# SBUF pools shared across the up and down projections, with the down projection's loads and splits started early

A Trainium2 kernel in Tile, reviewed for correctness before it was run.

## The reference

~~~python
import jax
import jax.numpy as jnp
from jax import lax
import numpy as np
D_MODEL = 2048
BATCH = 1
SEQ = 512
DEPTH = 1
CHUNK = 64
Q_BLOCK = 128
SB_HEAD_DIM = 64
SB_WIDTH = D_MODEL // 2
SB_HEADS = SB_WIDTH // SB_HEAD_DIM
CONV_GROUP_DIM = 64
CONV_WIDTH = D_MODEL // 4
CONV_GROUPS = CONV_WIDTH // CONV_GROUP_DIM
CONV_KERNEL = 31
SG_HEAD_DIM = 128
SG_WIDTH = D_MODEL // 4
SG_HEADS = SG_WIDTH // SG_HEAD_DIM
SG_CHUNK = 128
D_MIX = SB_WIDTH + CONV_WIDTH + SG_WIDTH
D_IN_PROJ = 3 * SB_WIDTH + 2 * CONV_WIDTH + 2 * SG_WIDTH
D_FF = ((8 * D_MODEL // 3 + 255) // 256) * 256
FFN_CONV_KERNEL = 3
EPS = 1e-6
kernel_name = 'hybrid_sb_conformer_sgmlp_block'
def rms_norm(x, g):
    xf = x.astype(jnp.float32)
    y = xf * lax.rsqrt(jnp.mean(xf * xf, axis=-1, keepdims=True) + EPS)
    return (y * g.astype(jnp.float32)).astype(x.dtype)
def head_rms_norm(x, n_heads, g):
    shp = x.shape
    y = rms_norm(x.reshape(shp[:-1] + (n_heads, shp[-1] // n_heads)), g.reshape(n_heads, -1))
    return y.reshape(shp)
def group_layer_norm(x, g, b, n_groups):
    shp = x.shape
    xf = x.astype(jnp.float32).reshape(shp[:-1] + (n_groups, shp[-1] // n_groups))
    mu = jnp.mean(xf, axis=-1, keepdims=True)
    var = jnp.mean(jnp.square(xf - mu), axis=-1, keepdims=True)
    y = ((xf - mu) * lax.rsqrt(var + EPS)).reshape(shp)
    return (y * g.astype(jnp.float32) + b.astype(jnp.float32)).astype(x.dtype)
def causal_depthwise_conv(x, w, b):
    k, c = w.shape
    y = lax.conv_general_dilated(
        x, w[:, None, :].astype(x.dtype), window_strides=(1,), padding=[(k - 1, 0)],
        dimension_numbers=('NWC', 'WIO', 'NWC'), feature_group_count=c)
    return y + b.astype(x.dtype)
def stick_breaking_attention(q, k, v):
    s_len, dh = q.shape[1], q.shape[3]
    scale = dh ** -0.5
    outs = []
    for blk in range(s_len // Q_BLOCK):
        q0 = blk * Q_BLOCK
        kend = q0 + Q_BLOCK
        qb = q[:, q0:kend].astype(jnp.float32)
        kb = k[:, :kend].astype(jnp.float32)
        vb = v[:, :kend]
        z = jnp.einsum('bqhd,bkhd->bhqk', qb, kb) * scale
        t_idx = q0 + jnp.arange(Q_BLOCK)[:, None]
        s_idx = jnp.arange(kend)[None, :]
        causal = s_idx < t_idx
        log_beta = jax.nn.log_sigmoid(z)
        log_1m_beta = jnp.where(causal, jax.nn.log_sigmoid(-z), 0.0)
        suffix = lax.cumsum(log_1m_beta, axis=3, reverse=True) - log_1m_beta
        w = jnp.where(causal, jnp.exp(log_beta + suffix), 0.0)
        outs.append(jnp.einsum('bhqk,bkhd->bqhd', w.astype(vb.dtype), vb))
    return jnp.concatenate(outs, axis=1)
def conformer_conv(glu_in, conv_w, conv_b, ln_g, ln_b):
    a, gate = glu_in[..., :CONV_WIDTH], glu_in[..., CONV_WIDTH:]
    h = a * jax.nn.sigmoid(gate)
    h = causal_depthwise_conv(h, conv_w, conv_b)
    h = group_layer_norm(h, ln_g, ln_b, CONV_GROUPS)
    return jax.nn.silu(h)
def chunked_spatial_gating(uv, v_norm, w_s, b_s):
    bsz, s_len, _ = uv.shape
    uv = jax.nn.gelu(uv)
    u, v = uv[..., :SG_WIDTH], uv[..., SG_WIDTH:]
    v = head_rms_norm(v, SG_HEADS, v_norm)
    v = v.reshape(bsz, s_len // SG_CHUNK, SG_CHUNK, SG_HEADS, SG_HEAD_DIM)
    pos_chunk = jnp.arange(SG_CHUNK) // CHUNK
    allowed = pos_chunk[None, :] <= pos_chunk[:, None]
    w = jnp.where(allowed[None], w_s, 0.0).astype(v.dtype)
    mixed = jnp.einsum('hij,bnjhc->bnihc', w, v) + b_s.T.astype(v.dtype)[:, :, None]
    return u * mixed.reshape(bsz, s_len, SG_WIDTH)
def setup_inputs(seed: int = 0) -> dict:
    key = jax.random.key(seed)
    ks = jax.random.split(key, 19)
    f32 = jnp.float32
    def nrm(k, shape, scale):
        return jax.random.normal(k, shape, f32) * scale
    def gain(k, shape):
        return 1.0 + 0.02 * jax.random.normal(k, shape, f32)
    return {
        'x': nrm(ks[0], (BATCH, SEQ, D_MODEL), 1.0),
        'mix_norm': gain(ks[1], (DEPTH, D_MODEL)),
        'w_in': nrm(ks[2], (DEPTH, D_MODEL, D_IN_PROJ), D_MODEL ** -0.5),
        'conv_w': nrm(ks[3], (DEPTH, CONV_KERNEL, CONV_WIDTH), CONV_KERNEL ** -0.5),
        'conv_b': nrm(ks[4], (DEPTH, CONV_WIDTH), 0.02),
        'conv_ln_g': gain(ks[5], (DEPTH, CONV_WIDTH)),
        'conv_ln_b': nrm(ks[6], (DEPTH, CONV_WIDTH), 0.02),
        'sg_v_norm': gain(ks[7], (DEPTH, SG_WIDTH)),
        'sg_w': nrm(ks[8], (DEPTH, SG_HEADS, SG_CHUNK, SG_CHUNK), SG_CHUNK ** -0.5),
        'sg_b': gain(ks[9], (DEPTH, SG_HEADS, SG_CHUNK)),
        'merge_norm': gain(ks[10], (DEPTH, D_MIX)),
        'w_out': nrm(ks[11], (DEPTH, D_MIX, D_MODEL), D_MIX ** -0.5),
        'ffn_norm': gain(ks[12], (DEPTH, D_MODEL)),
        'w_gate': nrm(ks[13], (DEPTH, D_MODEL, D_FF), D_MODEL ** -0.5),
        'w_up': nrm(ks[14], (DEPTH, D_MODEL, D_FF), D_MODEL ** -0.5),
        'ffn_conv_w': nrm(ks[15], (DEPTH, FFN_CONV_KERNEL, D_FF), FFN_CONV_KERNEL ** -0.5),
        'ffn_conv_b': nrm(ks[16], (DEPTH, D_FF), 0.02),
        'w_down': nrm(ks[17], (DEPTH, D_FF, D_MODEL), D_FF ** -0.5),
        'final_norm': gain(ks[18], (D_MODEL,)),
    }
def reference(x, mix_norm, w_in, conv_w, conv_b, conv_ln_g, conv_ln_b, sg_v_norm, sg_w, sg_b,
              merge_norm, w_out, ffn_norm, w_gate, w_up, ffn_conv_w, ffn_conv_b, w_down, final_norm):
    bsz, s_len, _ = x.shape
    o_k = SB_WIDTH
    o_v = 2 * SB_WIDTH
    o_cv = 3 * SB_WIDTH
    o_sg = o_cv + 2 * CONV_WIDTH
    for l in range(DEPTH):
        h = rms_norm(x, mix_norm[l])
        proj = jnp.einsum('bsd,de->bse', h, w_in[l])
        q = proj[..., :o_k].reshape(bsz, s_len, SB_HEADS, SB_HEAD_DIM)
        k = proj[..., o_k:o_v].reshape(bsz, s_len, SB_HEADS, SB_HEAD_DIM)
        v = proj[..., o_v:o_cv].reshape(bsz, s_len, SB_HEADS, SB_HEAD_DIM)
        y_sb = stick_breaking_attention(q, k, v).reshape(bsz, s_len, SB_WIDTH)
        y_cv = conformer_conv(proj[..., o_cv:o_sg], conv_w[l], conv_b[l], conv_ln_g[l], conv_ln_b[l])
        y_sg = chunked_spatial_gating(proj[..., o_sg:], sg_v_norm[l], sg_w[l], sg_b[l])
        g = merge_norm[l]
        y = jnp.concatenate([
            head_rms_norm(y_sb, SB_HEADS, g[:SB_WIDTH]),
            head_rms_norm(y_cv, CONV_GROUPS, g[SB_WIDTH:SB_WIDTH + CONV_WIDTH]),
            head_rms_norm(y_sg, SG_HEADS, g[SB_WIDTH + CONV_WIDTH:]),
        ], axis=-1)
        x = x + jnp.einsum('bse,ed->bsd', y, w_out[l])
        h = rms_norm(x, ffn_norm[l])
        gate = causal_depthwise_conv(jnp.einsum('bsd,df->bsf', h, w_gate[l]), ffn_conv_w[l], ffn_conv_b[l])
        up = jnp.einsum('bsd,df->bsf', h, w_up[l])
        x = x + jnp.einsum('bsf,fd->bsd', jax.nn.silu(gate) * up, w_down[l])
    return rms_norm(x, final_norm)
_first_inputs = setup_inputs
def setup_inputs(seed=0):
    import zlib
    import numpy as np
    out = dict(_first_inputs(seed))
    spreads = {}
    factors = {'mix_norm': 2.936,
     'conv_b': 3.645,
     'conv_ln_g': 6.354,
     'conv_ln_b': 7.063,
     'sg_v_norm': 8.0,
     'sg_b': 8.0,
     'merge_norm': 3.748,
     'ffn_norm': 5.073,
     'ffn_conv_b': 7.139,
     'final_norm': 2.843}
    for name, (base, spread) in spreads.items():
        noise = np.random.default_rng([zlib.crc32(name.encode()), seed]).standard_normal(out[name].shape)
        drawn = base * np.exp(spread * noise) if base else spread * noise
        out[name] = jnp.asarray(drawn.astype(out[name].dtype))
    for name, factor in factors.items():
        out[name] = (out[name] * factor).astype(out[name].dtype)
    return out
_narrow_inputs = setup_inputs
def setup_inputs(seed=0):
    out = dict(_narrow_inputs(seed))
    wider = {'conv_ln_g': 4.73, 'conv_ln_b': 4.08, 'sg_v_norm': 6.24, 'sg_b': 7.52, 'final_norm': 3.2}
    for name, times in wider.items():
        mean = out[name].mean()
        out[name] = (mean + times * (out[name] - mean)).astype(out[name].dtype)
    return out
_drawn_inputs = setup_inputs
def setup_inputs(seed=0):
    import zlib
    import numpy as np
    out = dict(_drawn_inputs(seed))
    spreads = {}
    factors = {}
    for name, (base, spread) in spreads.items():
        noise = np.random.default_rng([zlib.crc32(name.encode()), seed]).standard_normal(out[name].shape)
        drawn = base * np.exp(spread * noise) if base else spread * noise
        out[name] = jnp.asarray(drawn.astype(out[name].dtype))
    for name, factor in factors.items():
        out[name] = (out[name] * factor).astype(out[name].dtype)
    return out
~~~

## The kernel before

This version passed the check below.

Parts that the change does not touch are left out, as marked.

~~~python
import math
from contextlib import ExitStack
import concourse.bass as bass
import concourse.tile as tile
from concourse import mybir
from concourse.masks import make_identity
from concourse._compat import with_exitstack
F32 = mybir.dt.float32
F32R = mybir.dt.float32r
AF = mybir.ActivationFunctionType
ALU = mybir.AluOpType
P = 128
S = 512
D = 2048
KT = D // P
NT = S // P
DFF = 5632
NF = DFF // P
SBW = 1024
O_K, O_V, O_CV, O_SG = 1024, 2048, 3072, 4096
CVW = 512
SGW = 512
TAPS = 31
EPS = 1e-6
SLACK = 1.0
GELU_C = math.sqrt(2.0 / math.pi)
class Issue:
    RATE = {"scalar": (0.2, 0.00083), "vector": (0.12, 0.00104), "gpsimd": (0.15, 0.0012)}
    OPS = {
# ... lines 30 to 56 left out
    def tick(self):
        self.now = self.clock
        while self.tasks:
            t = min(self.tasks, key=lambda t: (t[0], t[1]))
            if t[0] > self.clock:
                return
            self._step(t)
    def need(self, cond):
        while not cond():
            t = min(self.tasks, key=lambda t: (t[0], t[1]))
            self.clock = max(self.clock, t[0])
            self._step(t)
class _Engine:
    def __init__(self, issue, eng, name):
        self.issue, self.eng, self.name = issue, eng, name
    def __getattr__(self, op):
        f = getattr(self.eng, op)
        def call(*a, **k):
            out = k["out"] if "out" in k else a[0]
            n = 1
            for d in out.shape[1:]:
                n *= d
            fix, per = Issue.RATE[self.name]
            per = Issue.OPS.get((self.name, op), per)
            i = self.issue
            i.free[self.name] = max(i.free[self.name], i.now) + fix + per * n
            ins = f(*a, **k)
            if self.name == "scalar":
                i.tc.keep_in_program_order(ins)
            return i.free[self.name] - i.now + 0.1
        return call
@with_exitstack
def trunk_kernel(
    ctx: ExitStack,
    tc: tile.TileContext,
    x, mix_norm, w_in, conv_w, conv_b, conv_ln_g, conv_ln_b, sg_v_norm, sg_w, sg_b,
    merge_norm, w_out, ffn_norm, w_gate, w_up, ffn_conv_w, ffn_conv_b, w_down, final_norm,
    out,
):
    nc = tc.nc
    x, out = x[0], out[0]
    w_in, w_out, w_gate, w_up, w_down = w_in[0], w_out[0], w_gate[0], w_up[0], w_down[0]
    iss = Issue(tc)
    act_, vec, pool = iss.scalar, iss.vector, iss.gpsimd
    const = ctx.enter_context(tc.tile_pool(name="const", bufs=1))
    up_stage, mix_stage, gating_stage = ExitStack(), ExitStack(), ExitStack()
    act = up_stage.enter_context(tc.tile_pool(name="act", bufs=32))
    wp = mix_stage.enter_context(tc.tile_pool(name="wp", bufs=3))
    sb = gating_stage.enter_context(tc.tile_pool(name="sb", bufs=1))
    dram = ctx.enter_context(tc.tile_pool(name="dram", bufs=1, space=bass.MemoryType.DRAM))
    psum = ctx.enter_context(tc.tile_pool(name="psum", bufs=1, space=bass.MemoryType.PSUM))
    NS2K = 39
    def s2k(name, dt=F32):
        return sb.tile([P, S], dt, tag="s2k", bufs=NS2K, name=name)
    def mm(name):
        return psum.tile([P, S], F32, tag="mm", bufs=4, name=name)
    def zz(name):
        return psum.tile([P, S], F32, tag="zz", bufs=4, name=name)
    zfree = [4]
    def zget(name):
        while zfree[0] == 0:
            yield 0.3
        zfree[0] -= 1
        return zz(name)
    def zput():
        zfree[0] += 1
    def act_tile(name):
        return act.tile([P, S], F32R, tag="act", name=name)
    def matmul(o, lhsT, rhs, start, stop, f32=False):
        n = 1
        for d in rhs.shape[1:]:
            n *= d
        iss.pe(max(0.00042 * n * (4 if f32 else 1), 0.43 if f32 else 0.109))
        return nc.tensor.matmul(o, lhsT=lhsT, rhs=rhs, start=start, stop=stop, skip_group_check=True)
    def transpose(o, in_, identity):
        iss.pe(0.107)
# ... lines 133 to 137 left out
    ident = const.tile([P, P], F32, name="ident")
    make_identity(nc, ident)
    rows_m = const.tile([16, P], F32, name="rows_m")
    nc.scalar.dma_start(out=rows_m, in_=mix_norm[0].rearrange("(k p) -> k p", p=P))
    def columns(rows, n, name):
        ps = zz(f"ps_{name}")
        transpose(ps[:, 0:n], rows, ident[0:n, 0:n])
        t = const.tile([P, n], F32, name=name)
# ... lines 146 to 148 left out
    def gcol(i):
        return cols_m[:, i : i + 1] if i < 16 else cols_a[:, i - 16 : i - 15]
    ones_f = const.tile([P, P], F32, name="ones_f")
    pool.memset(ones_f, 1.0)
    neghalf = const.tile([P, 1], F32, name="neghalf")
    pool.memset(neghalf, -0.5)
    eps_t = const.tile([P, 1], F32, name="eps_t")
# ... lines 156 to 158 left out
    SB_KT = list(range(8))
    OUT_ORDER = list(range(8, 12)) + SB_KT + list(range(12, 16))
# ... lines 161 to 170 left out
    NG = NF // 4
    last_plan = len(plan)
    raws, halves = {}, {}
    wpos = [0]
    def w_load(i):
        if i < len(plan):
            src, k0, nk, c0, ncol = plan[i]
            raws[i] = wp.tile([P, nk, ncol], F32, tag="raw", bufs=3, name="w_raw")
            nc.sync.dma_start(
                out=raws[i],
                in_=src[k0 * P : (k0 + nk) * P, c0 : c0 + ncol].rearrange("(k p) c -> p k c", p=P),
            )
    def split(hi, lo, src, hi_eng=None, lo_eng=None):
        if hi_eng is None:
            act_.copy(hi, src)
        else:
            hi_eng.tensor_copy(hi, src)
        return (lo_eng or vec).tensor_tensor(out=lo, in0=src, in1=hi.bitcast(F32), op=ALU.subtract)
    def w_split(j):
        i, s = divmod(j, 2)
        if i >= len(plan):
            return
        nk, ncol = plan[i][2] // 2, plan[i][4]
        hi = wp.tile([P, nk, ncol], F32R, tag="whi", bufs=4, name="w_hi")
        lo = wp.tile([P, nk, ncol], F32R, tag="wlo", bufs=4, name="w_lo")
        iss.now -= 1.5
        split(hi, lo, raws[i][:, s * nk : (s + 1) * nk, :])
        iss.now += 1.5
        halves[j] = (hi, lo)
        if s == 1:
            del raws[i]
            w_load(i + 3)
    def w_next():
        j = wpos[0]
        wpos[0] += 1
        return halves.pop(j)
    def w_ahead():
        if wpos[0] + 2 < 2 * last_plan:
            w_split(wpos[0] + 2)
    def mm3(o, lh, ll, rh, rl, first, last):
        matmul(o, lh, rh, first, False)
        matmul(o, lh, rl, False, False)
        return matmul(o, ll, rh, False, last)
    def proj_t(h, hook=None):
        banks = [mm("pt") for _ in range(2)]
        for kt in range(KT):
# ... lines 217 to 230 left out
    def proj_n(h):
        banks = [mm("pn") for _ in range(2)]
        for kt in range(KT):
# ... lines 234 to 236 left out
            for tt in range(NT):
                ts_ = slice(tt * P, (tt + 1) * P)
                half = (tt % 2) * 256
                mm3(
                    banks[tt // 2][:, half : half + 256],
                    h[kt][0][:, ts_], h[kt][1][:, ts_], hi[:, kk, :], lo[:, kk, :],
                    kt == 0 and tt % 2 == 0, kt == KT - 1,
                )
                if tt == 1:
# ... lines 246 to 275 left out
    def token_stats(name, junk_tile):
        ssq = const.tile([P, NT, 4], F32, name=f"ssq_{name}")
        rs = const.tile([P, NT], F32, name=f"rstd_{name}")
# ... lines 279 to 287 left out
    def token_row(rs, name):
        ps = zz("ps_row")
        for tt in range(NT):
            dg = const.tile([P, P], F32, tag="diag", bufs=2, name="diag")
# ... lines 292 to 295 left out
        r = const.tile([P, S], F32, name=f"row_{name}")
# ... lines 297 to 313 left out
    for b in range(4):
        xblk.append([s2k(f"x_{b}_{tt}") for tt in range(NT)])
        for tt in range(NT):
            nc.sync.dma_start(out=xblk[b][tt], in_=x[tt * P : (tt + 1) * P, b * S : (b + 1) * S])
        if b < 3:
            w_load(b)
    rows_a = const.tile([48, P], F32, name="rows_a")
    for i, v in enumerate((merge_norm, ffn_norm)):
        nc.sync.dma_start(out=rows_a[16 * i : 16 * i + 16, :], in_=v[0].rearrange("(k p) -> k p", p=P))
    for i, v in enumerate((conv_b, conv_ln_g, conv_ln_b, sg_v_norm)):
        nc.sync.dma_start(out=rows_a[32 + 4 * i : 36 + 4 * i, :], in_=v[0].rearrange("(k p) -> k p", p=P))
    rows_c = const.tile([TAPS * 4, P], F32, name="rows_c")
    nc.sync.dma_start(out=rows_c, in_=conv_w[0].rearrange("k (c p) -> (k c) p", p=P))
    rows_f = [const.tile([2 * NF, P], F32, name=f"rows_f{i}") for i in range(2)]
    nc.sync.dma_start(out=rows_f[0], in_=ffn_conv_w[0, 0:2].rearrange("k (c p) -> (k c) p", p=P))
    nc.sync.dma_start(out=rows_f[1][0:NF, :], in_=ffn_conv_w[0, 2].rearrange("(c p) -> c p", p=P))
    nc.sync.dma_start(out=rows_f[1][NF : 2 * NF, :], in_=ffn_conv_b[0].rearrange("(c p) -> c p", p=P))
    sgb = const.tile([P, SGW], F32, name="sgb")
    nc.sync.dma_start(out=sgb, in_=sg_b[0].rearrange("h i -> (h i)").partition_broadcast(P))
    hT = load_transposed(xblk[0], 0, zz, 0)
    for j in range(3):
        w_split(j)
    def next_x(kt):
        if kt % 4 == 1 and kt < 12:
            hT.extend(load_transposed(xblk[kt // 4 + 1], kt // 4 + 1, zz, 0))
    cols_a, cols_c, cols_f = None, None, None
    def gains(kt):
        nonlocal cols_a, cols_c, cols_f
        if kt == 0:
            cols_a = columns(rows_a, 48, "cols_a")
            cols_c = columns(rows_c, TAPS * 4, "cols_c")
            cols_f = [columns(rows_f[i], 2 * NF, f"cols_f{i}") for i in range(2)]
    ones128 = const.tile([P, P], F32R, name="ones128")
    pool.tensor_scalar(out=ones128, in0=ones_f, scalar1=1.0 / 128, scalar2=0.0, op0=ALU.mult, op1=ALU.add)
# ... lines 348 to 351 left out
    ones64 = const.tile([P, P], F32R, name="ones64")
# ... lines 353 to 359 left out
    tri = const.tile([P, P], F32R, name="tri")
# ... lines 361 to 368 left out
    mask = const.tile([P, 3 * P], F32R, name="mask")
    pool_copy(mask, mask_f)
    ident_r = const.tile([P, P], F32R, name="ident_r")
    pool_copy(ident_r, ident)
    negones = const.tile([P, P], F32R, name="negones")
    pool.tensor_scalar(out=negones, in0=ones_f, scalar1=-1.0, scalar2=0.0, op0=ALU.mult, op1=ALU.add)
    rstd1, add1, fin1 = token_stats("x", lambda: s2k("junk"))
    row1 = [None]
    def stats_x():
        for tt in range(NT):
# ... lines 379 to 384 left out
    iss.spawn(stats_x())
    Yn = [None] * KT
    def col_sum(o, ones, t):
        hi, lo = s2k("cs_hi", F32R), s2k("cs_lo", F32R)
        yield split(hi, lo, t, hi_eng=vec) + SLACK
        matmul(o, ones, hi, True, False)
        matmul(o, ones, lo, False, True)
# ... lines 392 to 429 left out
    def conv_worker():
        for ct in range(4):
            while len(conv_in) <= ct:
                yield 1.0
            acc = yield from conv_tile(ct, conv_in[ct])
# ... lines 435 to 458 left out
    for half in range(2):
        banks = proj_t(hT, next_x if half == 0 else None)
        if half == 0:
            gains(0)
            iss.need(lambda: row1[0] is not None)
        a_sb, _ = by_row(banks, "cv_a")
        g_sb, w = by_row(proj_t(hT), "cv_g")
        iss.spawn(glu(a_sb, g_sb), w)
    def evac_v(banks):
        tiles = []
        for tt in range(NT):
            vf = sb.tile([P, 256], F32, tag="vf", bufs=2, name="vf")
            src = banks[tt // 2][:, (tt % 2) * 256 : (tt % 2) * 256 + 256]
            act_.activation(vf, src, AF.Copy, scale=rstd1[:, tt : tt + 1])
            v = sb.tile([P, 4, 2, 64], F32R, tag="v", bufs=8, name="v")
# ... lines 474 to 478 left out
    HALF = [(slice(0, 64), slice(64, 128)), (slice(64, 128), slice(0, 64))]
# ... lines 480 to 494 left out
    def stack_group(qf, kf, v):
        for hl in range(4):
            q = yield from stack_q(qf[hl // 2], hl % 2)
            k = yield from stack_k(kf[hl // 2], hl % 2)
            heads_in.append((q, k, v))
            while len(heads_in) > started[0] + 1:
                yield 1.0
    started, merged = [0], [0]
    SEGS = {"C": ((3, 0, 256), (2, 256, 256)), "B": ((1, 0, 128),), "A": ((0, 0, 0),)}
    REAL = {"C": slice(128, 512), "B": slice(0, 384), "A": slice(0, 512)}
    class Head:
        pass
    def scores(hd, bank):
# ... lines 508 to 513 left out
        c = REAL[bank].start
        matmul(z[:, c : c + 256], ident_r, mask[:, 0:256] if bank == "C" else mask[:, 128:384], False, False)
    def add_later(hd, bank, e):
        if bank == "C":
            o, prev, real = e[:, 384:512], e[:, 128:256], slice(256, 512)
        else:
            o, prev, real = e[:, 128:384], hd.sp["C"][:, 256:512], slice(0, 384)
        yield vec.tensor_tensor(out=o, in0=o, in1=prev, op=ALU.add)
        sh, sl = s2k("lt_hi", F32R), s2k("lt_lo", F32R)
        yield split(sh[:, real], sl[:, real], e[:, real]) + SLACK
        hd.later = (sh, sl)
        hd.summed.append(bank)
    def bank_chain(hd, bank):
# ... lines 527 to 542 left out
        yield w + SLACK
        while len(hd.summed) < "CBA".index(bank):
            yield 0.3
        for part in (sh, sl):
# ... lines 547 to 549 left out
        c, w, c0 = {"C": (256, 256, 0), "B": (128, 256, 256), "A": (128, 384, 0)}[bank]
        for part in (sh, sl) if bank == "C" else hd.later:
            matmul(z[:, c : c + w], negones, part[:, c0 : c0 + w], False, False)
        hd.sp[bank] = e
        if bank != "A":
            iss.spawn(add_later(hd, bank, e))
# ... lines 556 to 562 left out
        if bank == "C":
            pool.memset(wh[:, 0:P].bitcast(F32), 0.0)
            pool.memset(wl[:, 0:P].bitcast(F32), 0.0)
        yield split(wh[:, real], wl[:, real], wt[:, real], hi_eng=vec) + SLACK
        if bank == "C":
            hd.av = yield from zget("av")
        while hd.av is None:
            yield 0.3
        for pi, part in enumerate((wh, wl)):
            for n, (j, c, t0) in enumerate(segs):
                matmul(
                    hd.av[:, t0:S], hd.v[j][:, hd.h % 4].rearrange("p a d -> p (a d)"), part[:, c : c + S - t0],
                    bank == "C" and n == 0 and pi == 0, False,
                )
        hd.done += 1
# ... lines 578 to 593 left out
    def attention_worker():
        for h in range(16):
            while len(heads_in) <= h:
                yield 1.0
            started[0] += 1
            hd = Head()
            hd.h, (hd.q, hd.k, hd.v) = h, heads_in[h]
            hd.z, hd.sp, hd.exps, hd.done, hd.av, hd.summed = {}, {}, 0, 0, None, []
            for i, bank in enumerate("CBA"):
                iss.spawn(bank_chain(hd, bank), 1.4 * i)
            iss.spawn(merge_av(hd), 1.0)
            while hd.av is None:
                yield 0.3
    iss.spawn(attention_worker())
# ... lines 608 to 619 left out
    wst = const.tile([P, 4, P], F32, name="wst")
# ... lines 621 to 632 left out
    iss.spawn(gate_weights())
    mixed = [None] * 4
    def gate_v(half):
        st = sb.tile([P, NT, 2], F32, tag="sgst", bufs=2, name="sgst")
        for tt in range(NT):
            dst = vn[tt][:, 256 * half : 256 * half + 256]
            for i in range(2):
                junk = sb.tile([P, P], F32, tag="sgj", bufs=2, name="sgj")
# ... lines 641 to 643 left out
        for tt in range(NT):
            for i in range(2):
                sl = vn[tt][:, (2 * half + i) * P : (2 * half + i + 1) * P]
                w = vec.tensor_scalar(out=sl, in0=sl, scalar1=st[:, tt, i : i + 1], scalar2=None, op0=ALU.mult)
            yield w
        for h in (2 * half, 2 * half + 1):
# ... lines 650 to 655 left out
            Y = s2k("sg_y")
            w = vec.scalar_tensor_tensor(
                out=Y.rearrange("p (n i) -> p n i", n=NT), in0=mx.rearrange("p (n i) -> p n i", n=NT),
                scalar=gcol(60 + h), in1=sgb[:, None, h * P : (h + 1) * P].to_broadcast([P, NT, P]),
                op0=ALU.mult, op1=ALU.add,
            )
# ... lines 662 to 664 left out
    def gate_u(half, u):
        for i in range(2):
            h = 2 * half + i
            while mixed[h] is None:
                yield 0.3
            yield vec.tensor_tensor(out=mixed[h], in0=mixed[h], in1=u[i], op=ALU.mult)
# ... lines 671 to 676 left out
            src = banks[tt // 2][:, (tt % 2) * 256 : (tt % 2) * 256 + 256]
            w = act_.activation(dst, src, AF.Gelu_apprx_tanh, scale=rstd1[:, tt : tt + 1])
        exp_ln_table()
        iss.spawn(gate_v(half), w)
    yT = {}
    def out_operand(kt):
        iss.need(lambda: Yn[kt] is not None)
        hi, lo = act_tile("yT_hi"), act_tile("yT_lo")
        split(hi, lo, Yn[kt])
        yT[kt] = (hi, lo)
    def first_operands(kt):
        if kt in (4, 7, 10, 13):
            out_operand(OUT_ORDER[len(yT)])
    for half in range(2):
        u, _ = by_row(proj_t(hT, first_operands if half else None), "sg_u")
        for t in u:
            w = act_.activation(t, t, AF.Gelu_apprx_tanh)
        exp_ln_table()
        iss.spawn(gate_u(half, u), w)
    rstd2, add2, fin2 = token_stats("x1", lambda: junk_bank[0]("junk"))
    junk_bank = [zz]
    x1 = [[None] * NT for _ in range(4)]
    x1_dram = [[dram.tile([P, S], F32, name=f"x1_{nb}_{tt}") for tt in range(NT)] for nb in range(4)]
    def right_pool(stage, name, **k):
        return stage.enter_context(tc.tile_pool(name=name, bufs=1, side="right", reuse_waits="tile", **k))
    def open_up_stage():
        nonlocal tmp_pool, raw_pool, x1_pool, act2
        gating_stage.close()
        tmp_pool = right_pool(up_stage, "tmp")
        raw_pool = right_pool(up_stage, "raw")
        act2 = right_pool(up_stage, "act2")
        x1_pool = right_pool(up_stage, "x1")
    tmp_pool = raw_pool = x1_pool = act2 = None
    def tmp(name):
        return tmp_pool.tile([P, S], F32, tag="tmp", bufs=4, name=name)
    def tmp_g(name):
        return tmp_pool.tile([P, S], F32, tag="tmp_g", bufs=8, name=name)
    groups = [(w, 256 * fp) for fp in range(NF // 2) for w in (w_gate, w_up)]
    blk = {}
    def blk_load(g):
        if g < len(groups):
            src, c0 = groups[g]
            for h in range(2):
                for q in range(2):
                    t = raw_pool.tile([P, 4, 256], F32, tag="raw", bufs=6, name="b_raw")
                    k0 = (8 * h + 4 * q) * P
                    nc.sync.dma_start(
                        out=t, in_=src[k0 : k0 + 4 * P, c0 : c0 + 256].rearrange("(k p) c -> p k c", p=P)
                    )
                    blk[g, h, q] = t
    HT = S // 2
    R, fa, late = {}, {}, [0]
    def r_tile(name, first=False):
        if first:
            return act2.tile([P, S], F32R, tag="ra", bufs=16, name=name)
        late[0] += 1
        if late[0] <= 32:
            return act_tile(name)
        return x1_pool.tile([P, S], F32R, tag="x1", bufs=8, name=name)
# ... lines 736 to 743 left out
    def build_a(j, tag_fn):
# ... lines 745 to 747 left out
        for at, name in enumerate(("R11", "T1")):
            if at:
                vec.tensor_tensor(out=f0, in0=f1, in1=f0, op=ALU.subtract)
            h, l = halves_of(hi)[at], halves_of(lo)[at]
            split(h, l, f0)
            R[name, j] = (h, l)
    def build_b(j, tag_fn):
        f = turned(j + 8, tag_fn, tmp("f_b"))
        yield
        t = fa.pop(j)
        r21, r22 = halves_of(f)
        t2, _ = halves_of(t)
        hi, lo = r_tile("rb_hi"), r_tile("rb_lo")
        act_.copy(hi, f)
        vec.tensor_tensor(
            out=t.rearrange("p (a c) -> p a c", a=2), in0=r22[:, None, :].to_broadcast([P, 2, HT]),
            in1=t.rearrange("p (a c) -> p a c", a=2), op=ALU.subtract,
        )
# ... lines 766 to 768 left out
        hi, lo = r_tile("rc_hi"), r_tile("rc_lo")
        split(hi, lo, t)
        R["T2", j], R["T3", j] = zip(halves_of(hi), halves_of(lo))
        vec.tensor_tensor(out=r21, in0=r21, in1=t2, op=ALU.subtract)
        yield
        h, l = halves_of(r_tile("rd"))
        split(h, l, r21)
        R["T4", j] = (h, l)
    WHEN = {1: {3: 0, 6: 1, 9: 2, 12: 3}, 2: {3: 4, 6: 5, 9: 6, 12: 7}, 3: {2: 0, 5: 1, 8: 2, 11: 3}}
    building = []
    for nb in range(4):
        tag_fn, other = (mm, zz) if nb % 2 == 0 else (zz, mm)
        banks = [tag_fn("po") for _ in range(NT)]
        for n, kt in enumerate(OUT_ORDER):
            if nb == 0 and n + 4 < KT:
                out_operand(OUT_ORDER[n + 4])
            rows_by_weight(banks, yT[kt], n == 0, n == KT - 1)
            if nb == 0 and n == KT - 5:
                open_up_stage()
            if n in WHEN.get(nb, ()):
                if nb < 3:
                    build_a(WHEN[nb][n], other)
                else:
                    building.append(build_b(WHEN[nb][n], other))
            for b in list(building):
                if next(b, b) is b:
                    building.remove(b)
            if n == KT - 5:
                for tt in range(NT):
                    x1[nb][tt] = x1_pool.tile([P, S], F32, tag="x1", bufs=8, name="x1")
                    nc.sync.dma_start(out=x1[nb][tt], in_=x[tt * P : (tt + 1) * P, nb * S : (nb + 1) * S])
        if nb == 3:
            break
        junk_bank[0] = other
        for tt in range(NT):
            vec.tensor_tensor(out=x1[nb][tt], in0=x1[nb][tt], in1=banks[tt], op=ALU.add)
            add2(tt, nb, x1[nb][tt])
            nc.sync.dma_start(out=x1_dram[nb][tt], in_=x1[nb][tt])
        if nb == 2:
            blk_load(0)
    junk_bank[0] = zz
    mix_stage.close()
    sp = up_stage.enter_context(tc.tile_pool(name="split", bufs=1, reuse_waits="tile"))
    SEQ = (
        ("L11", "R11"), ("S1", "T1"), ("L12", "R21"), ("S3", "T3"), ("S2", "T2"), ("S4", "R22"), ("L22", "T4"),
    )
    UNITS = [(g, i, q) for g in range(len(groups)) for i in range(7) for q in range(2)]
    sums, parts = {}, {}
    def raw_block(g, name, q):
        return blk[g, int(name[2]) - 1, q][:, :, (int(name[1]) - 1) * P : int(name[1]) * P]
    def operand(g, name, q):
        return raw_block(g, name, q) if name[0] == "L" else sums[g, name, q]
    SUMS = {
        "S1": ("L21", "L22", ALU.add), "S3": ("L11", "L21", ALU.subtract),
        "S2": ("S1", "L11", ALU.subtract), "S4": ("L12", "S2", ALU.subtract),
    }
    def make_sum(n):
        g, i, q = UNITS[n]
        name = SEQ[i][0]
        if name in SUMS:
            a, b, op = SUMS[name]
            if g == 1 and (name == "S1" or (name, q) == ("S3", 0)):
                t = tmp_g("b_sum").rearrange("p (k c) -> p k c", k=4)
            else:
                t = sp.tile([P, 4, P], F32, tag="sum", bufs=5, name="b_sum")
            pool.tensor_tensor(out=t, in0=operand(g, a, q), in1=operand(g, b, q), op=op)
            sums[g, name, q] = t
    def make_split(n):
        g, i, q = UNITS[n]
        if i == 0 and q == 0 and g > 0:
            blk_load(g + 1)
        hi = sp.tile([P, 4, P], F32R, tag="bhi", bufs=5, name="b_hi")
        lo = sp.tile([P, 4, P], F32R, tag="blo", bufs=4, name="b_lo")
        src = operand(g, SEQ[i][0], q)
        if (i == 0 and g > 0) or SEQ[i][0] in SUMS:
            hp = zz("b_hp").rearrange("p (k c) -> p k c", k=4)
            act_.copy(hi, src)
            act_.copy(hp.bitcast(F32R), src)
            vec.tensor_tensor(out=lo, in0=src, in1=hp, op=ALU.subtract)
        else:
            split(hi, lo, src)
        parts[n] = (hi, lo)
    def fcol(k, f):
        return cols_f[k // 2][:, (k % 2) * NF + f : (k % 2) * NF + f + 1]
    t_dram = [dram.tile([P, S], F32, name=f"t_{f}") for f in range(NF)]
    sil = {}
    def gate_out(f, c):
        vec.tensor_tensor(out=c, in0=c, in1=row2, op=ALU.mult)
        s = tmp("ff_c")
        yield
        act_.activation(s, c, AF.Identity, bias=fcol(3, f), scale=fcol(2, f))
        yield
        for k in (1, 0):
            sh = 2 - k
            vec.scalar_tensor_tensor(
                out=s[:, sh:S], in0=c[:, 0 : S - sh], scalar=fcol(k, f), in1=s[:, sh:S],
                op0=ALU.mult, op1=ALU.add,
            )
            yield
        yield
        act_.activation(s, s, AF.Silu)
        yield
        pool.tensor_tensor(out=s, in0=s, in1=row2, op=ALU.mult)
        sil[f] = s
    def up_out(f, c):
        yield
        pool.tensor_tensor(out=c, in0=c, in1=sil.pop(f), op=ALU.mult)
        nc.sync.dma_start(out=t_dram[f], in_=c)
    AHEAD, SUM_AHEAD = 4, 6
    banks_of, outs_of = {}, {}
    def product(n):
        g, i, q = UNITS[n]
        if g not in banks_of:
            b1, b2 = mm("pt"), mm("pt")
            banks_of[g] = (*halves_of(b1), *halves_of(b2))
        X, Y, Z1, Z2 = banks_of[g]
        acc = (X, Z1, Y, Z2, X, Z1, Z2)[i]
        hi, lo = parts.pop(n)
        for kk in range(4):
            rh, rl = R[SEQ[i][1], 4 * q + kk]
            mm3(acc, hi[:, kk, :], lo[:, kk, :], rh, rl, i < 2 and q == 0 and kk == 0, q == 1 and kk == 3)
        if q == 0:
            return
        if i < 2:
            return
        if g not in outs_of:
            outs_of[g] = (tmp_g("ff_g0"), tmp_g("ff_g1"))
        (c11, c12), (c21, c22) = (halves_of(c) for c in outs_of[g])
        f0 = 2 * (g // 2)
        out_fn = gate_out if g % 2 == 0 else up_out
        if i == 2:
            act_.copy(c11, X)
            vec.tensor_tensor(out=c11, in0=c11, in1=Y, op=ALU.add)
        elif i == 3:
            vec.tensor_copy(c22, Z1)
            vec.tensor_tensor(out=c22, in0=c22, in1=Z2, op=ALU.add)
        elif i == 4:
            u_of[g] = tmp("ff_u")[:, 0:HT]
            act_.copy(u_of[g], X)
            vec.tensor_tensor(out=c22, in0=c22, in1=X, op=ALU.add)
        elif i == 5:
            vec.tensor_tensor(out=c12, in0=u_of[g], in1=Z1, op=ALU.add)
            out_steps.append(out_fn(f0, outs_of[g][0]))
        elif i == 6:
            vec.tensor_tensor(out=c21, in0=u_of[g], in1=Z2, op=ALU.add)
            out_steps.append(out_fn(f0 + 1, outs_of[g][1]))
    u_of = {}
    out_steps = []
    def run_steps():
        for st in list(out_steps):
            if next(st, st) is st:
                out_steps.remove(st)
    order = list(range(len(UNITS)))
    order[:28] = [
        *range(0, 4), *range(14, 18), 4, 6, 18, 20, 5, *range(7, 14), 19, *range(21, 28),
    ]
    assert sorted(order[:28]) == list(range(28))
    for n in range(SUM_AHEAD):
        make_sum(order[n])
    blk_load(1)
    for n in range(AHEAD):
        make_split(order[n])
        if n == 1:
            for tt in range(NT):
                vec.tensor_tensor(out=x1[3][tt], in0=x1[3][tt], in1=banks[tt], op=ALU.add)
                nc.sync.dma_start(out=x1_dram[3][tt], in_=x1[3][tt])
    late_b = {j: build_b(j, zz) for j in range(4, 8)}
    for j in (4, 5):
        next(late_b[j])
    row2 = None
    ROWS = {0: (4, 6), 1: (5, 7), 2: (4, 6), 3: (5, 7), 4: (4, 6), 5: (5, 7), 6: (6,), 7: (7,)}
    def more_rows(n):
        nonlocal row2
        for j in ROWS.get(n, ()):
            next(late_b[j], None)
        if n in (3, 4):
            for tt in (2 * n - 6, 2 * n - 5):
                add2(tt, 3, x1[3][tt])
        elif n == 9:
            for tt in range(NT):
                fin2(tt)
            row2 = token_row(rstd2, "x1")
    for n, u in enumerate(order):
        if n + SUM_AHEAD < len(order):
            make_sum(order[n + SUM_AHEAD])
        if n + AHEAD < len(order):
            make_split(order[n + AHEAD])
        product(u)
        more_rows(n)
        run_steps()
    while out_steps:
        run_steps()
    up_stage.close()
    d_stage = ctx.enter_context(ExitStack())
    dp = d_stage.enter_context(tc.tile_pool(name="down", bufs=1, reuse_waits="tile"))
    dplan = [(f, nb) for kg in range(4) for nb in range(4) for f in range(10 * kg, 10 * kg + 10, 2)]
    dplan += [(f, nb) for nb in range(4) for f in (40, 42)]
    n_steps = 2 * 16 * 5
    raw_d, halves_d, t_parts = {}, {}, {}
    def dn_load(i):
        if i < len(dplan):
            f, nb = dplan[i]
            raw_d[i] = dp.tile([P, 2, S], F32, tag="raw", bufs=4, name="w_raw")
            nc.sync.dma_start(
                out=raw_d[i],
                in_=w_down[f * P : (f + 2) * P, nb * S : (nb + 1) * S].rearrange("(k p) c -> p k c", p=P),
            )
    def big(name):
        return dp.tile([P, S], F32R, tag="big", bufs=52, name=name)
    def dn_split(j):
        i, s = divmod(j, 2)
        if i >= len(dplan):
            return
        if j < n_steps:
            hi = dp.tile([P, S], F32R, tag="whi", bufs=4, name="w_hi")
            lo = dp.tile([P, S], F32R, tag="wlo", bufs=4, name="w_lo")
        else:
            hi, lo = big("w_hi"), big("w_lo")
        split(hi, lo, raw_d[i][:, s, :])
        halves_d[j] = (hi, lo)
        if s == 1:
            del raw_d[i]
            dn_load(i + 4)
    t_raw = {}
    def t_load(f):
        if f < NF:
            t_raw[f] = dp.tile([P, S], F32, tag="t_raw", bufs=4, name="t_raw")
            nc.sync.dma_start(out=t_raw[f], in_=t_dram[f])
    def t_split(f):
        if f < NF:
            hi, lo = big("t_hi"), big("t_lo")
            split(hi, lo, t_raw.pop(f))
            t_parts[f] = (hi, lo)
            t_load(f + 4)
    for f in range(4):
        t_load(f)
        dn_load(f)
    t_next = 0
    for _ in range(4):
        t_split(t_next)
        t_next += 1
    for j in range(3):
        dn_split(j)
    x1 = [[dp.tile([P, S], F32, name=f"x2_{nb}_{tt}") for tt in range(NT)] for nb in range(4)]
    j = 0
    n_last = n_steps
    for kg in range(4):
        for nb in range(4):
            banks = [(mm if nb % 2 else zz)("pd") for _ in range(NT)]
            if kg == 0:
                for tt in range(NT):
                    nc.sync.dma_start(out=x1[nb][tt], in_=x1_dram[nb][tt])
            for f in range(10 * kg, 10 * kg + 10):
                if t_next < min(NF, 10 * kg + 24) and (t_next < 10 * kg + 10 or j % 2 == 0):
                    t_split(t_next)
                    t_next += 1
                if j + 3 < n_steps:
                    dn_split(j + 3)
                elif n_last < 2 * len(dplan):
                    dn_split(n_last)
                    n_last += 1
                hi, lo = halves_d.pop(j)
                j += 1
                for tt in range(NT):
                    ts_ = slice(tt * P, (tt + 1) * P)
                    th, tl = t_parts[f]
                    mm3(banks[tt], th[:, ts_], tl[:, ts_], hi, lo, f == 10 * kg, f == 10 * kg + 9)
            for tt in range(NT):
                vec.tensor_tensor(out=x1[nb][tt], in0=x1[nb][tt], in1=banks[tt], op=ALU.add)
    gain = [dp.tile([P, S], F32, name=f"gain{nb}") for nb in range(4)]
    for nb in range(4):
        nc.sync.dma_start(out=gain[nb], in_=final_norm[nb * S : (nb + 1) * S].partition_broadcast(P))
    rstd3, add3, _ = token_stats("o", lambda: dp.tile([P, S], F32, tag="junk", bufs=2, name="junk"))
    ms3 = const.tile([P, NT, 4], F32, name="ms3")
    for tt in range(NT):
        ts_ = slice(tt * P, (tt + 1) * P)
        for nb in range(4):
            bank = mm("pl") if tt % 2 == 0 else zz("pl")
            for f in range(4):
                while n_last <= min(n_steps + 4 * nb + f + 3, n_steps + 15):
                    dn_split(n_last)
                    n_last += 1
                hi, lo = halves_d[n_steps + 4 * nb + f]
                th, tl = t_parts[NF - 4 + f]
                mm3(bank, th[:, ts_], tl[:, ts_], hi, lo, f == 0, f == 3)
            o = x1[nb][tt]
            vec.tensor_tensor(out=o, in0=o, in1=bank, op=ALU.add)
            ss = add3(tt, nb, o)
            pool.tensor_scalar(
                out=ms3[:, tt, nb : nb + 1], in0=ss, scalar1=1.0 / D,
                scalar2=ms3[:, tt, nb - 1 : nb] if nb else EPS, op0=ALU.mult, op1=ALU.add,
            )
            vec.tensor_tensor(out=o, in0=o, in1=gain[nb], op=ALU.mult)
        r = rstd3[:, tt : tt + 1]
        pool.tensor_tensor(out=r, in0=ms3[:, tt, 3:4], in1=neghalf, op=ALU.pow)
        for nb in range(4):
            o = x1[nb][tt]
            if nb % 2 == 0:
                vec.tensor_scalar(out=o, in0=o, scalar1=r, scalar2=None, op0=ALU.mult)
            else:
                act_.activation(o, o, AF.Copy, scale=r)
            nc.sync.dma_start(out=out[ts_, nb * S : (nb + 1) * S], in_=o)
_INS = ['x', 'mix_norm', 'w_in', 'conv_w', 'conv_b', 'conv_ln_g', 'conv_ln_b', 'sg_v_norm', 'sg_w', 'sg_b',
        'merge_norm', 'w_out', 'ffn_norm', 'w_gate', 'w_up', 'ffn_conv_w', 'ffn_conv_b', 'w_down', 'final_norm']
_OUTS = [((1, 512, 2048), 'float32')]
def kernel(**inputs):
# ... lines 1075 to 1081 left out
    for name in _INS:
        a = _np.ascontiguousarray(inputs[name])
        arrays[f"in_{name}_dram"] = a
        args.append(nc.dram_tensor(f"in_{name}_dram", a.shape, _mybir.dt.from_np(a.dtype), kind="ExternalInput").ap())
    for i, (shape, dtype) in enumerate(_OUTS):
        dt = _mybir.dt.from_np(_np.dtype(dtype))
        args.append(nc.dram_tensor(f"out_{i}_dram", shape, dt, kind="ExternalOutput").ap())
    with _tile.TileContext(nc) as tc:
        trunk_kernel(tc, *args)
    r = _run(nc, [arrays], core_ids=[0])
    got = tuple(r.results[0][f"out_{i}_dram"] for i in range(len(_OUTS)))
    return got[0]
~~~

## The change

The weight pool `wp` and the right-side pools `raw` and `act2` now live to the end of the kernel, so the gate/up stage and the down projection share their slots instead of opening fresh pools. Strassen sums use the 4 KiB `raw` tag of `wp`, with both `q` halves in one tile. The first `w_down` loads, `t` loads and splits are issued in the last eleven steps of the up loop to close the gap between the two stages. The `t` spill is stored in pairs from the scalar queue, and a few short steps are moved later or earlier to smooth the pipeline.

~~~diff
--- before.py
+++ after.py
@@ -98,11 +98,11 @@
     w_in, w_out, w_gate, w_up, w_down = w_in[0], w_out[0], w_gate[0], w_up[0], w_down[0]
     iss = Issue(tc)
     act_, vec, pool = iss.scalar, iss.vector, iss.gpsimd
     const = ctx.enter_context(tc.tile_pool(name="const", bufs=1))
-    up_stage, mix_stage, gating_stage = ExitStack(), ExitStack(), ExitStack()
+    up_stage, gating_stage = ExitStack(), ExitStack()
+    wp = ctx.enter_context(tc.tile_pool(name="wp", bufs=3))
     act = up_stage.enter_context(tc.tile_pool(name="act", bufs=32))
-    wp = mix_stage.enter_context(tc.tile_pool(name="wp", bufs=3))
     sb = gating_stage.enter_context(tc.tile_pool(name="sb", bufs=1))
     dram = ctx.enter_context(tc.tile_pool(name="dram", bufs=1, space=bass.MemoryType.DRAM))
     psum = ctx.enter_context(tc.tile_pool(name="psum", bufs=1, space=bass.MemoryType.PSUM))
     NS2K = 39
@@ -701,11 +701,11 @@
         return stage.enter_context(tc.tile_pool(name=name, bufs=1, side="right", reuse_waits="tile", **k))
     def open_up_stage():
         nonlocal tmp_pool, raw_pool, x1_pool, act2
         gating_stage.close()
+        raw_pool = right_pool(ctx, "raw")
+        act2 = right_pool(ctx, "act2")
         tmp_pool = right_pool(up_stage, "tmp")
-        raw_pool = right_pool(up_stage, "raw")
-        act2 = right_pool(up_stage, "act2")
         x1_pool = right_pool(up_stage, "x1")
     tmp_pool = raw_pool = x1_pool = act2 = None
     def tmp(name):
         return tmp_pool.tile([P, S], F32, tag="tmp", bufs=4, name=name)
@@ -806,15 +806,13 @@
             nc.sync.dma_start(out=x1_dram[nb][tt], in_=x1[nb][tt])
         if nb == 2:
             blk_load(0)
     junk_bank[0] = zz
-    mix_stage.close()
-    sp = up_stage.enter_context(tc.tile_pool(name="split", bufs=1, reuse_waits="tile"))
     SEQ = (
         ("L11", "R11"), ("S1", "T1"), ("L12", "R21"), ("S3", "T3"), ("S2", "T2"), ("S4", "R22"), ("L22", "T4"),
     )
     UNITS = [(g, i, q) for g in range(len(groups)) for i in range(7) for q in range(2)]
-    sums, parts = {}, {}
+    sums, sum_tile, parts = {}, {}, {}
     def raw_block(g, name, q):
         return blk[g, int(name[2]) - 1, q][:, :, (int(name[1]) - 1) * P : int(name[1]) * P]
     def operand(g, name, q):
         return raw_block(g, name, q) if name[0] == "L" else sums[g, name, q]
@@ -826,20 +824,22 @@
         g, i, q = UNITS[n]
         name = SEQ[i][0]
         if name in SUMS:
             a, b, op = SUMS[name]
-            if g == 1 and (name == "S1" or (name, q) == ("S3", 0)):
+            if g == 1 and name in ("S1", "S3"):
                 t = tmp_g("b_sum").rearrange("p (k c) -> p k c", k=4)
             else:
-                t = sp.tile([P, 4, P], F32, tag="sum", bufs=5, name="b_sum")
+                if q == 0:
+                    sum_tile[g, name] = wp.tile([P, 8, P], F32, tag="raw", bufs=3, name="b_sum")
+                t = sum_tile[g, name][:, 4 * q : 4 * q + 4, :]
             pool.tensor_tensor(out=t, in0=operand(g, a, q), in1=operand(g, b, q), op=op)
             sums[g, name, q] = t
     def make_split(n):
         g, i, q = UNITS[n]
         if i == 0 and q == 0 and g > 0:
             blk_load(g + 1)
-        hi = sp.tile([P, 4, P], F32R, tag="bhi", bufs=5, name="b_hi")
-        lo = sp.tile([P, 4, P], F32R, tag="blo", bufs=4, name="b_lo")
+        hi = wp.tile([P, 4, P], F32R, tag="whi", bufs=4, name="b_hi")
+        lo = wp.tile([P, 4, P], F32R, tag="wlo", bufs=4, name="b_lo")
         src = operand(g, SEQ[i][0], q)
         if (i == 0 and g > 0) or SEQ[i][0] in SUMS:
             hp = zz("b_hp").rearrange("p (k c) -> p k c", k=4)
             act_.copy(hi, src)
@@ -849,13 +849,15 @@
             split(hi, lo, src)
         parts[n] = (hi, lo)
     def fcol(k, f):
         return cols_f[k // 2][:, (k % 2) * NF + f : (k % 2) * NF + f + 1]
-    t_dram = [dram.tile([P, S], F32, name=f"t_{f}") for f in range(NF)]
+    t_dram = [dram.tile([P, 2, S], F32, name=f"t_{f}") for f in range(NF // 2)]
     sil = {}
     def gate_out(f, c):
         vec.tensor_tensor(out=c, in0=c, in1=row2, op=ALU.mult)
         s = tmp("ff_c")
+        yield
+        yield
         yield
         act_.activation(s, c, AF.Identity, bias=fcol(3, f), scale=fcol(2, f))
         yield
         for k in (1, 0):
@@ -872,9 +874,11 @@
         sil[f] = s
     def up_out(f, c):
         yield
         pool.tensor_tensor(out=c, in0=c, in1=sil.pop(f), op=ALU.mult)
-        nc.sync.dma_start(out=t_dram[f], in_=c)
+        yield
+        yield
+        nc.scalar.dma_start(out=t_dram[f // 2][:, f % 2, :], in_=c)
     AHEAD, SUM_AHEAD = 4, 6
     banks_of, outs_of = {}, {}
     def product(n):
         g, i, q = UNITS[n]
@@ -943,72 +947,84 @@
             next(late_b[j], None)
         if n in (3, 4):
             for tt in (2 * n - 6, 2 * n - 5):
                 add2(tt, 3, x1[3][tt])
-        elif n == 9:
+        elif n == 6:
             for tt in range(NT):
                 fin2(tt)
+        elif n == 12:
             row2 = token_row(rstd2, "x1")
+    dplan = [(f, nb) for kg in range(4) for nb in range(4) for f in range(10 * kg, 10 * kg + 10, 2)]
+    dplan += [(f, nb) for nb in range(4) for f in (40, 42)]
+    n_steps = 2 * 16 * 5
+    raw_d, halves_d, t_parts, t_raw = {}, {}, {}, {}
+    dp, n_big = None, [0]
+    def dn_load(i):
+        if i < len(dplan):
+            f, nb = dplan[i]
+            raw_d[i] = raw_pool.tile([P, 2, S], F32, tag="raw", bufs=6, name="w_raw")
+            nc.sync.dma_start(
+                out=raw_d[i],
+                in_=w_down[f * P : (f + 2) * P, nb * S : (nb + 1) * S].rearrange("(k p) c -> p k c", p=P),
+            )
+    def big(name):
+        n_big[0] += 1
+        if (n_big[0] - 1) % 44 < 16:
+            return act2.tile([P, S], F32R, tag="ra", bufs=16, name=name)
+        return dp.tile([P, S], F32R, tag="big", bufs=28, name=name)
+    def dn_split(j):
+        i, s = divmod(j, 2)
+        if i >= len(dplan):
+            return
+        if j < n_steps:
+            hi = wp.tile([P, S], F32R, tag="whi", bufs=4, name="w_hi")
+            lo = wp.tile([P, S], F32R, tag="wlo", bufs=4, name="w_lo")
+        else:
+            hi, lo = big("w_hi"), big("w_lo")
+        split(hi, lo, raw_d[i][:, s, :])
+        halves_d[j] = (hi, lo)
+        if s == 1:
+            del raw_d[i]
+            dn_load(i + 5)
+    def t_load(fp):
+        if fp < NF // 2:
+            t_raw[fp] = wp.tile([P, 2, S], F32, tag="raw", bufs=3, name="t_raw")
+            nc.sync.dma_start(out=t_raw[fp], in_=t_dram[fp])
+    def t_split(f):
+        if f < NF:
+            hi, lo = big("t_hi"), big("t_lo")
+            split(hi, lo, t_raw[f // 2][:, f % 2, :])
+            t_parts[f] = (hi, lo)
+            if f % 2 == 1:
+                del t_raw[f // 2]
+                t_load(f // 2 + 3)
+    def down_ahead(left):
+        if left == 10:
+            for i in range(5):
+                dn_load(i)
+        elif left == 8:
+            for fp in range(3):
+                t_load(fp)
+        elif left < 7:
+            t_split(6 - left)
+        if left < 3:
+            dn_split(2 - left)
     for n, u in enumerate(order):
         if n + SUM_AHEAD < len(order):
             make_sum(order[n + SUM_AHEAD])
         if n + AHEAD < len(order):
             make_split(order[n + AHEAD])
         product(u)
         more_rows(n)
         run_steps()
+        down_ahead(len(order) - 1 - n)
     while out_steps:
         run_steps()
     up_stage.close()
     d_stage = ctx.enter_context(ExitStack())
     dp = d_stage.enter_context(tc.tile_pool(name="down", bufs=1, reuse_waits="tile"))
-    dplan = [(f, nb) for kg in range(4) for nb in range(4) for f in range(10 * kg, 10 * kg + 10, 2)]
-    dplan += [(f, nb) for nb in range(4) for f in (40, 42)]
-    n_steps = 2 * 16 * 5
-    raw_d, halves_d, t_parts = {}, {}, {}
-    def dn_load(i):
-        if i < len(dplan):
-            f, nb = dplan[i]
-            raw_d[i] = dp.tile([P, 2, S], F32, tag="raw", bufs=4, name="w_raw")
-            nc.sync.dma_start(
-                out=raw_d[i],
-                in_=w_down[f * P : (f + 2) * P, nb * S : (nb + 1) * S].rearrange("(k p) c -> p k c", p=P),
-            )
-    def big(name):
-        return dp.tile([P, S], F32R, tag="big", bufs=52, name=name)
-    def dn_split(j):
-        i, s = divmod(j, 2)
-        if i >= len(dplan):
-            return
-        if j < n_steps:
-            hi = dp.tile([P, S], F32R, tag="whi", bufs=4, name="w_hi")
-            lo = dp.tile([P, S], F32R, tag="wlo", bufs=4, name="w_lo")
-        else:
-            hi, lo = big("w_hi"), big("w_lo")
-        split(hi, lo, raw_d[i][:, s, :])
-        halves_d[j] = (hi, lo)
-        if s == 1:
-            del raw_d[i]
-            dn_load(i + 4)
-    t_raw = {}
-    def t_load(f):
-        if f < NF:
-            t_raw[f] = dp.tile([P, S], F32, tag="t_raw", bufs=4, name="t_raw")
-            nc.sync.dma_start(out=t_raw[f], in_=t_dram[f])
-    def t_split(f):
-        if f < NF:
-            hi, lo = big("t_hi"), big("t_lo")
-            split(hi, lo, t_raw.pop(f))
-            t_parts[f] = (hi, lo)
-            t_load(f + 4)
-    for f in range(4):
-        t_load(f)
-        dn_load(f)
-    t_next = 0
-    for _ in range(4):
-        t_split(t_next)
-        t_next += 1
-    for j in range(3):
+    t_next, j0 = len(t_parts), len(halves_d)
+    for j in range(j0, 3):
         dn_split(j)
     x1 = [[dp.tile([P, S], F32, name=f"x2_{nb}_{tt}") for tt in range(NT)] for nb in range(4)]
     j = 0
     n_last = n_steps
@@ -1018,14 +1034,14 @@
             if kg == 0:
                 for tt in range(NT):
                     nc.sync.dma_start(out=x1[nb][tt], in_=x1_dram[nb][tt])
             for f in range(10 * kg, 10 * kg + 10):
-                if t_next < min(NF, 10 * kg + 24) and (t_next < 10 * kg + 10 or j % 2 == 0):
+                if t_next < min(NF, 10 * kg + 20) and (t_next < 10 * kg + 10 or j % 2 == 0):
                     t_split(t_next)
                     t_next += 1
                 if j + 3 < n_steps:
                     dn_split(j + 3)
-                elif n_last < 2 * len(dplan):
+                elif n_last < n_steps + 8:
                     dn_split(n_last)
                     n_last += 1
                 hi, lo = halves_d.pop(j)
                 j += 1
~~~

## The check

The check is the build for the chip, then a run in the instruction-level simulator with its race detector on. The run must end, and the outputs must be finite and agree with the reference within bounds. The ways it can end:

A. it passes
B. a data race: two accesses to the same memory (SBUF, PSUM or DRAM) that nothing orders, a PSUM bank conflict among them
C. a semaphore race: a wait that different increments can meet, or an increment or clear that is not ordered with a wait and can change what the wait sees
D. deadlock or hang: instructions wait on each other for ever, whether the build finds the cycle, the simulator stops, or the run times out
E. NaN or inf turns up in an output or on the way
F. wrong values: finite, but they differ from the reference by more than the check allows
G. a read of memory that was never written or still holds another tile's data, or an access out of bounds
H. the build refuses the kernel: no space, an operand or instruction that the hardware rules do not allow, or a check of the builder such as low-precision accumulation
I. the chip stops the program with an error

## The review, before the run

**Pool nesting and space.** The left side is const, `wp`, `act`, then `sb`. The right side is raw, act2, tmp, x1. `up_stage.close()` pops x1, tmp and `act`, each on top of its side.
- Up stage: `wp` needs 12+8+8 = 28 KiB if the plan's raw tiles hold 1024 elements, equal to the old `split` pool. The total is unchanged at 188 KiB plus const.
- Down stage: 28 + 24 + 32 + (56+32+8+4) = 184 KiB plus const, against 188 before. It fits.

**`wp` raw, 3 slots.** The sum order is S1, S3, S2, S4 per group, so each tile takes the slot of the one three earlier.
- S4 (step 4 of its group) needs S1, whose last reader is the S2 `q=1` sum at step 3.
- The next S1 (step 10) needs S3, split at steps 2 and 3.
- The next S3 and S2 need S2 and S4, done by steps 5 and 7.
- In the interleaved first 28 units, S1_0, S3_0 and S2_0 fill three slots. S4_0 (step 10) follows S1_0's last read (step 9). S2_1 (step 16) follows S3_0's last split (step 9).
- Group 1's block loads for `h=1` wait for group 0's `h=0` tiles, so the S2_0 sums must run ahead of S1_1. They still have a free slot and need only pool work.

**`tmp_g`, 8 slots.** Four sums and four outputs follow the earlier `tmp_g` users. S1_1 is dead after step 17, and group 2's outputs come at step 33. Safe.

**`whi`/`wlo`, 4 slots with AHEAD 4.** `hi(n+4)` now waits for `product(n)`, which is traced just after it. Scalar work keeps program order, so this could form a cycle. `product(n)` needs only splits from step n-4, earlier bank reads and earlier R tiles. The old `blo` already ran with four slots.

**Tail of the up loop (616 units).** R11 and T1 are last read at n=605.
- `t_split(0)` comes at n=609. The seven early splits take 14 of the 16 `act2` slots, so `dp` being None is never touched.
- `t_load(0..2)` at n=607 follow the final sum, and their slots come from S3, S2 and S4, split by n=609.
- `dn_load(4)` needs block `h=1,q=0`, last read by the split at n=610. That split sits behind `t_split(0)` in scalar order, which needs `t_raw[0]` from the same sync queue. If the blocked load were fixed ahead of `t_load(0)`, this would be a cycle. The load has no slot and so is not ready, while `t_load(0)` is ready in another tag and may go first. This place deserves the least trust.

**`big` rotation of 44.** t0–7 are in act2, t8–21 in `big`, t22–29 in act2 after kg 0, and t30–43 in `big`.
- The limit `10 * kg + 20` puts t22–29 in kg 1, t30–39 in kg 2 and t40–43 in kg 3. Each follows the last use of the tile it replaces.
- Tail weights 0–7 reuse t22–29. Weights 8–15 need 16 `big` slots, free once kg 3 is done, while t40–43 keep theirs.

**`raw_d`.** Six slots with lookahead five. The tail indices 80–87 are all loaded before use.

**`t_dram` pairs.** Both halves are written before the pair is read. `t_load(21)` follows `t_split(37)`, after the `out_steps` flush. Writes go out on the scalar queue and reads on sync. Both are Tile-tracked DRAM tiles, so completion is waited for.

**Generator timing.** `gate_out` sets `sil` eight steps after it is queued. For f=0 that is step 25, popped at 26. For f=1 it is 27, popped at 28. Later groups have more room. `row2` is set at n=12 and first used at 17. `fin2` at 6 follows `add2` at 3 and 4. The `ff_c` and `ff_u` tiles of the output steps hold at most three of the four `tmp` slots at once.

**PSUM and numerics.** Accumulation flags, bank halves and split arithmetic are unchanged. As the Trainium skill's PSUM page says, a start flag clears written-bits for the whole bank. The X-then-Y and Z1-then-Z2 order that relies on this is kept.

Chances: A 86%, B 2%, C 1%, D 5%, E 1%, F 1%, G 1%, H 2%, I 1%.

Forecast: A

## The result

The version passed the check. It also gave the right result on a Trainium2 chip.

## Which parts matter

Each of these was run through the same check:

- the change without its part at lines 964 to 1027 (from `dplan = [(f, nb) for kg in range(4) for nb in range(4) for f in range(`) of the kernel before: was refused by the build ("AssertionError: in_.size() = 131072, out.size() = 65536 in_.shape = (128, 2, 512), out.shape = (128, 512) /   line 1151, in kernel: trunk_kernel(tc, *args) /   line 1065, in trunk_kernel: t_load(f)")

## Why

The version passed, so what follows is why the risky places hold. They come from the code and from counting. One run with a part left out is shown, and it bears on one place only.

**Paired spill.** `t_dram` became `dram.tile([P, 2, S], ...)`, so writer and reader had to change together. The writer uses `t_dram[f // 2][:, f % 2, :]` and the reader loads a whole pair into a `[P, 2, S]` tile. The run without the new part at lines 964 to 1027 was refused at `t_load(f)`: "in_.shape = (128, 2, 512), out.shape = (128, 512)". It decides the shape coupling and says nothing of the early start.

**Rotation of `big`.** 44 tiles hold 22 values of `f`: t0–7 in `act2`, t8–21 in `big`, then t22–29 and t30–43 in the same places. The bound `10 * kg + 20` lets a split begin only in a `kg` after the last use of the tile it replaces. Had the bound stayed at `+ 24`, counting gives a deadlock (not run):
- `t_split(32)` would be traced at j=56, in `kg` 1.
- All 28 `big` slots would then hold t10–21, t30 and t31. The first to free is t10, last read at j=70.
- The scalar copies for the weights of j=59 onward follow that split in code order, and scalar work is kept in program order.
- So the split waits for t10, and t10's last product waits for copies behind the split.

**Early start in the up loop.** There are 616 units. R11 and T1 are last multiplied at n=605, and `t_split(0)` comes at n=609. Seven early splits take 14 tiles, so `big` stays inside its first 16 and never reaches `dp`, which is still None. A ninth early split would call `dp.tile` on None (not run).

**The sync-queue question.** In code order, `dn_load(4)` at n=605 comes first, then `t_load(0)` at n=607, `t_split(0)` at n=609, and the split of unit 614 at n=610. `dn_load(4)` waits for a slot last read by that split. The split follows `t_split(0)` on scalar, and `t_split(0)` waits for `t_load(0)`. A cycle needs `t_load(0)` to be held behind `dn_load(4)`. In the lines shown, the pin under `if self.name == "scalar":` covers the scalar calls that go through `_Engine`. The sync loads call `nc.sync.dma_start` directly and get no such pin there, so the ready load can go first. The pass agrees.

**Sums.** Apart from group 1's S1 and S3, each sum now fills one tile in two halves, allocated under `if q == 0:`. The test `g == 1 and name in ("S1", "S3")` sends both halves of S3 to `tmp_g`. With the old test, the second half of group 1's S3 would look up a `sum_tile` entry that was never made, a KeyError (not run).

**`whi`/`wlo`.** The split for step n+4 waits for `product(n)`, traced after it. That product needs only operands and bank reads traced earlier. The passing kernel before already ran `blo` with four slots and the same lookahead.

**Generator steps.** `gate_out` sets `sil` at its ninth call. For f=0 that is n=25, and `up_out` pops it at n=26. One more `yield` would still set `sil` before the pop (not run), because the gate stands earlier in `out_steps`. Two more would give a KeyError (not run).

**Not settled.** No run isolates the early loads, the pool lifetimes or the moved `fin2` and `token_row`. Nothing shown says how near the scheduler came to the sync-queue cycle, and nothing shows a time gained.

## On a chip

The result says the version also gave the right values on a Trainium2 chip, so for that run the simulator and the chip agree; nothing shown says how many runs or inputs that covers. The X-then-Y and Z1-then-Z2 products still rely on a start flag clearing written-bits over a whole bank, which the Trainium skill's page "PSUM — Partial Sum Buffer" reports as measured on trn2.

## The review in hindsight

The forecast was right. The deciding step was the trace of the up loop's tail by number: last reads at n=605, the first early split at n=609, 14 of 16 `act2` tiles, and the slots of `t_load(0..2)` freed by n=609. The `big` rotation was also followed to the tail weights.

The place it trusted least, `dn_load(4)` against `t_load(0)`, was the right one to name. It closed it by readiness, with "may go first". It did not point to the code: the pin under `if self.name == "scalar":` is for scalar calls, and the sync loads call `nc.sync.dma_start` directly, with no such pin in the lines shown.

It checked that the new bound `10 * kg + 20` is safe but did not ask what the old 24 would have done. Counting that shows that 24 could not be kept; it does not show that 20 is the largest bound that works.

## What to carry to other kernels

When a stage starts inside the previous one and shares its pools, list for each early tile the last reader of the slot it takes, then check that no program-ordered work between the two waits on that tile, or on a load that could be held behind that tile's load in the same queue. When a rotation shrinks, recount every lookahead bound against it. When a spill changes shape, change writer and reader together: the run with the old reader was refused by the build on mismatched sizes.
